# A change to a kernel

A Trainium2 kernel in Tile for eight cores. Each change is traced through the code before it is run; then its result is given, and at the end why.

## The inputs

From the reference program:

~~~python
D_MODEL = 2048
BATCH = 1
SEQ = 1024
DEPTH = 1
N_MIXERS = 4
MIX_WIDTH = D_MODEL
RMS_EPS = 1e-6
NEG_INF = -1e30
S5_GROUP = 16
S5_GROUPS = MIX_WIDTH // S5_GROUP
S5_STATE = 64
S5_DT_MIN = 1e-3
S5_DT_MAX = 1e-1
DIFF_HEADS = 16
DIFF_HEAD_DIM = MIX_WIDTH // (2 * DIFF_HEADS)
Q_BLOCK = 128
MOBA_HEADS = 16
MOBA_HEAD_DIM = MIX_WIDTH // MOBA_HEADS
MOBA_BLOCK = 256
MOBA_TOPK = 3
MOBA_Q_CHUNK = 16
SWA_Q_HEADS = 32
SWA_KV_HEADS = 4
SWA_HEAD_DIM = MIX_WIDTH // SWA_Q_HEADS
SWA_WINDOW = 128
kernel_name = 'hybrid_s5_diff_moba_swa_trunk'
_drawn_inputs = setup_float32
def setup_float32(seed: int = 0) -> dict:
    key = jax.random.key(0)
    ks = jax.random.split(key, 32)
    f32 = jnp.float32
    d, e = D_MODEL, MIX_WIDTH
    n_a, n_b, n_c, n_d = (_n_layers_of(0), _n_layers_of(1), _n_layers_of(2), _n_layers_of(3))
    g, p, c = S5_GROUPS, S5_STATE, S5_GROUP
    def nrm(k, shape, scale):
        return jax.random.normal(k, shape, f32) * scale
    swa_cols = SWA_Q_HEADS * SWA_HEAD_DIM + 2 * SWA_KV_HEADS * SWA_HEAD_DIM + e
    n_idx = jnp.arange(p, dtype=f32)
    return {
        'x': nrm(ks[0], (BATCH, SEQ, d), 1.0),
        'pre_norm': 1.0 + nrm(ks[1], (DEPTH, d), 0.02),
        'post_norm': 1.0 + nrm(ks[2], (DEPTH, d), 0.02),
        's5_w_in': nrm(ks[3], (n_a, d, 2 * e), d ** -0.5),
        's5_a_re': -0.5 + nrm(ks[4], (n_a, g, p), 0.01),
        's5_a_im': math.pi * n_idx + nrm(ks[5], (n_a, g, p), 0.01),
        's5_log_dt': jax.random.uniform(ks[6], (n_a, g), f32, math.log(S5_DT_MIN), math.log(S5_DT_MAX)),
        's5_b_re': nrm(ks[7], (n_a, g, p, c), (2 * c) ** -0.5),
        's5_b_im': nrm(ks[8], (n_a, g, p, c), (2 * c) ** -0.5),
        's5_c_re': nrm(ks[9], (n_a, g, c, p), 0.5),
        's5_c_im': nrm(ks[10], (n_a, g, c, p), 0.5),
        's5_d': nrm(ks[11], (n_a, e), 1.0),
        's5_w_glu': nrm(ks[12], (n_a, e, e), e ** -0.5),
        's5_b_glu': nrm(ks[13], (n_a, e), 0.01),
        's5_w_out': nrm(ks[14], (n_a, e, d), e ** -0.5),
        'diff_w_in': nrm(ks[15], (n_b, d, 4 * e), d ** -0.5),
        'diff_lq1': nrm(ks[16], (n_b, DIFF_HEAD_DIM), 0.1),
        'diff_lk1': nrm(ks[17], (n_b, DIFF_HEAD_DIM), 0.1),
        'diff_lq2': nrm(ks[18], (n_b, DIFF_HEAD_DIM), 0.1),
        'diff_lk2': nrm(ks[19], (n_b, DIFF_HEAD_DIM), 0.1),
        'diff_subln': 1.0 + nrm(ks[20], (n_b, 2 * DIFF_HEAD_DIM), 0.02),
        'diff_w_out': nrm(ks[21], (n_b, e, d), e ** -0.5),
        'moba_w_in': nrm(ks[22], (n_c, d, 4 * e), d ** -0.5),
        'moba_w_out': nrm(ks[23], (n_c, e, d), e ** -0.5),
        'swa_w_in': nrm(ks[24], (n_d, d, swa_cols), d ** -0.5),
        'swa_sinks': nrm(ks[25], (n_d, SWA_Q_HEADS), 0.5),
        'swa_w_out': nrm(ks[26], (n_d, e, d), e ** -0.5),
    }
def setup_float32(seed=0):
    import zlib
    import numpy as np
    out = dict(_drawn_inputs(seed))
    spreads = {}
    factors = {'post_norm': 3.904, 's5_a_re': 8.0, 's5_b_glu': 8.0}
    for name, (base, spread) in spreads.items():
        noise = np.random.default_rng([zlib.crc32(name.encode()), seed]).standard_normal(out[name].shape)
        drawn = base * np.exp(spread * noise) if base else spread * noise
        out[name] = jnp.asarray(drawn.astype(out[name].dtype))
    for name, factor in factors.items():
        out[name] = (out[name] * factor).astype(out[name].dtype)
    return out
def setup_inputs():
    return {k: jnp.asarray(v).astype(jnp.bfloat16) for k, v in setup_float32(0).items()}
~~~

## The kernel

This version passes the check below.

~~~python
import math
import ml_dtypes
import numpy as np
from concourse import bass, mybir
from concourse.libnrt import PhysicalAddress, get_dma_mask_from_physical, logical_to_physical_core_id
AF = mybir.ActivationFunctionType
OP = mybir.AluOpType
BF = mybir.dt.bfloat16
F32 = mybir.dt.float32
CORES = ("core_a", "core_b", "hbm")
GROUPS = [list(range(8))]
P = 128
EPS = 1e-6
MAGIC = 12582912.0
TWO_PI = 6.283185
N_LO = -7
PW = 129
PIECES = (1, 1, 2, 2, 2, 2, 2, 2, 2)
def input_shard_spec():
    return {
        "s5_a_re": (None, CORES, None),
        "s5_a_im": (None, CORES, None),
        "s5_log_dt": (None, CORES),
        "s5_b_re": (None, CORES, None, None),
        "s5_b_im": (None, CORES, None, None),
        "s5_c_re": (None, CORES, None, None),
        "s5_c_im": (None, CORES, None, None),
        "s5_d": (None, CORES),
        "s5_b_glu": (None, CORES),
        "post_norm": (None, CORES),
        "s5_w_glu": (None, None, CORES),
        "s5_w_out": (None, None, CORES),
    }
def _consts():
    i = np.arange(P)
    mask = (i[None, :] // 16 >= i[:, None] // 16).astype(np.float32)
    swap = np.zeros((P, P))
    swap[i, (i + 64) % P] = 1.0
    cb = np.concatenate([mask, swap], axis=1).astype(ml_dtypes.bfloat16)
    sg = np.where(i < 64, 1.0, -1.0)[:, None]
    cf = np.concatenate(
        [
            np.tile(np.arange(N_LO, N_LO + 16), (P, 1)),
            sg,
            -sg,
            TWO_PI * sg,
            np.full((P, 1), math.pi / 2),
            np.full((P, 1), EPS),
            np.full((P, 1), -0.5),
        ],
        axis=1,
    ).astype(np.float32)
    return np.eye(P).astype(ml_dtypes.bfloat16), cb, cf
def kernel(tc, ins, outs):
    nc = tc.nc
    with (
        tc.sbuf_pool(name="big", bufs=1) as big,
        tc.sbuf_pool(name="sm", bufs=1) as sm,
        tc.psum_pool(name="psum", bufs=1) as psum,
        tc.manual_schedule(),
    ):
        _body(tc, nc, ins, outs, big, sm, psum)
def _body(tc, nc, ins, outs, big, sm, psum):
    V, S, G, T, SY = nc.vector, nc.scalar, nc.gpsimd, nc.tensor, nc.sync
    def at(off, shape, dt, name):
        return big.tile(shape, dt, name=name, offset=off)
    def K(shape, dt, name, bufs=1):
        return sm.tile(shape, dt, name=name, tag=name, bufs=bufs)
    def ps(tag, bufs=1, dt=F32):
        return psum.tile([P, 512 if dt == F32 else 1024], dt, name=tag, tag=tag, bufs=bufs)
    def tt(out, a, b, op, eng=V):
        eng.tensor_tensor(out=out, in0=a, in1=b, op=op)
    def ts(out, a, s1, o0, s2=None, o1=OP.bypass, eng=V):
        if s2 is None:
            eng.tensor_scalar(out=out, in0=a, scalar1=s1, scalar2=None, op0=o0)
        else:
            eng.tensor_scalar(out=out, in0=a, scalar1=s1, scalar2=s2, op0=o0, op1=o1)
    def bc_in(ap, n):
        return ap.unsqueeze(2).to_broadcast([P, ap.shape[1], n])
    def bc_out(ap, n):
        return ap.unsqueeze(1).to_broadcast([P, n, ap.shape[1]])
    pid = SY.partition_id()
    id_np, cb_np, cf_np = _consts()
    id_d = nc.inline_tensor(id_np, name="id")
    cb_d = nc.inline_tensor(cb_np, name="cb")
    cf_d = nc.inline_tensor(cf_np, name="cf")
    w_u = at(0, [P, 16, 256], BF, "w_u")
    w_z = at(8192, [P, 16, 256], BF, "w_z")
    w_g = at(16384, [P, 16, 256], BF, "w_g")
    gT = at(24576, [P, 2, 1024], BF, "gT")
    sz = at(28672, [P, 2, 1024], BF, "sz")
    GA = 32768
    aw = at(GA, [P, 16, 128], F32, "aw")
    ar = at(GA + 8192, [P, 16, 128], F32, "ar")
    prod1 = at(GA + 16384, [P, 16, 128], BF, "prod1")
    prod2 = at(GA + 20480, [P, 16, 128], BF, "prod2")
    BtT = at(GA + 24576, [P, 16, 128], BF, "BtT")
    dD = at(GA + 28672, [P, 16, 128], BF, "dD")
    HA = 65536
    h_all, off = [], HA
    for i, n in enumerate(PIECES):
        w = n * 128 + (2 if i == len(PIECES) - 1 else 0)
        h_all.append(at(off, [P, 8, w], BF, f"h_all{i}"))
        off += 16 * w
    where = [(i, j) for i, n in enumerate(PIECES) for j in range(n)]
    SS = 99328
    x_own = at(SS, [P, 2048], BF, "x_own")
    h_mine = at(SS + 4096, [P, 2050], BF, "h_mine")
    UT = at(SS + 8256, [P, 16, 128], BF, "UT")
    COS = at(SS + 12352, [P, 16, 128], BF, "COS")
    SIN = at(SS + 16448, [P, 16, 128], BF, "SIN")
    ON = at(SS + 20544, [P, 16, 128], BF, "ON")
    O2 = at(SS + 24640, [P, 16, 128], BF, "O2")
    M0 = at(SS + 28736, [P, 16, 128], BF, "M0")
    Bt = [at(SS + 32832 + 3072 * q, [P, 8, 192], BF, f"Bt{q}") for q in range(2)]
    rhoT = at(SS + 38976, [P, 16, 128], F32, "rhoT")
    SW = SS + 47168
    XR = 157056
    xo = XR + 16384
    names = ("wP", "rP", "eP", "sP", "cP", "Pr", "Pi", "BB1", "BB2", "bt1", "bt2")
    wP, rP, eP, sP, cP, Pr, Pi, BB1, BB2, bt1, bt2 = (
        at(xo + 1024 * i, [P, 16, 16], BF if n.startswith("BB") else F32, n) for i, n in enumerate(names)
    )
    BC = at(xo + 11264, [P, 512], BF, "BC")
    C1 = at(xo + 12288, [P, 16, 16], BF, "C1")
    C2 = at(xo + 12800, [P, 16, 16], BF, "C2")
    Er = at(XR, [P, 16, 15, 16], BF, "Er")
    Ei = at(XR + 7680, [P, 16, 15, 16], BF, "Ei")
    BCn = at(GA + 16384, [16, 2, 64, 16], BF, "BCn")
    CC = at(xo + 14336, [P, 2, 128], BF, "CC")
    idt = K([P, 128], BF, "idt")
    cb = K([P, 256], BF, "cb")
    cf = K([P, 22], F32, "cf")
    kiot = K([P, 128], F32, "kiot")
    onest = K([P, 128], BF, "onest")
    ident, kio, ones = idt[:], kiot[:], onest[:]
    mask, swap = (cb[:, 128 * j : 128 * j + 128] for j in range(2))
    nvec = cf[:, 0:16]
    sg, nsg, tpisg, halfpi, epsc, mhalf = (cf[:, 16 + j : 17 + j] for j in range(6))
    prmr = K([16, 5, 128], BF, "prmr")
    prm = K([P, 80], F32, "prm")
    dtb = K([P, 16], BF, "dtb")
    gain_o = K([P, 256], BF, "gain_o")
    zero = K([P, 512], BF, "zero")
    V.memset(zero[:], 0.0)
    V.memset(onest[:], 1.0)
    S.dma_start(out=idt[:], in_=id_d[:])
    S.dma_start(out=prmr[:, 2], in_=ins["pre_norm"][0].rearrange("(k p) -> k p", p=P))
    for h, nm in enumerate(("s5_b_re", "s5_b_im")):
        S.dma_start(out=BCn[:, h], in_=ins[nm][0])
    S.dma_start(
        out=prmr[:, 3].rearrange("g (t c) -> g t c", t=8),
        in_=ins["s5_d"][0].rearrange("(g c) -> g c", c=16).unsqueeze(1).to_broadcast([16, 8, 16]),
    )
    S.dma_start(out=prmr[0:2, 4], in_=ins["s5_b_glu"][0].rearrange("(h p) -> h p", p=P))
    for j, nm in enumerate(("s5_a_re", "s5_a_im")):
        G.dma_start(
            out=prmr[:, j].rearrange("g (h p) -> g h p", h=2),
            in_=ins[nm][0].unsqueeze(1).to_broadcast([16, 2, 64]),
        )
    G.dma_start(out=dtb[:], in_=ins["s5_log_dt"][0:1, :].to_broadcast([P, 16]))
    G.iota(kiot[:], pattern=[[1, 128]], base=0, channel_multiplier=0, allow_small_or_imprecise_dtypes=True)
    xk = ins["x"][0].rearrange("(k t) d -> k t d", t=8)
    def load_own(lo, hi):
        SY.dma_start(
            out=x_own[:, lo:hi], in_=xk[:, bass.ds(pid, 1), lo:hi].rearrange("k o d -> k (o d)")
        )
    load_own(0, 256)
    load_own(256, 1024)
    wiv = ins["s5_w_in"][0].rearrange("(k p) n -> p k n", p=P)
    UQ = (0, 4, 6, 8, 11, 16)
    def load_u(q):
        k0, k1 = UQ[q], UQ[q + 1]
        SY.dma_start(out=w_u[:, k0:k1], in_=wiv[:, k0:k1, bass.ds(pid * 256, 256)])
    load_u(0)
    SY.dma_start(out=cf[:], in_=cf_d[:])
    def small(name, n=16):
        return K([P, n], F32, name)
    rho, v8, rA = small("rho"), small("v8"), small("rA", 8)
    lrdt, lrc, v, vr, tmp, mag1 = (small(n) for n in ("lrdt", "lrc", "v", "vr", "tmp", "mag1"))
    den, f1, f2, rden = (small(n) for n in ("den", "f1", "f2", "rden"))
    def square(hh):
        S.activation(
            gT[:, hh], x_own[:, 1024 * hh : 1024 * hh + 1024], AF.Square, accum_out=ssq[:, hh : hh + 1]
        )
    def prep_exponents():
        tt(lrdt[:], lr, dt[:], OP.mult)
        tt(v[:], li, dt[:], OP.mult)
        ts(lrc[:], lrdt[:], -10.0, OP.max)
        ts(v[:], v[:], 1.0 / (2 * math.pi), OP.mult)
        tt(eP[:], bc_in(lrc[:], 16), bc_out(nvec, 16), OP.mult)
        S.activation(eP[:], eP[:], AF.Exp)
        S.activation(mag1[:], lrdt[:], AF.Exp)
        S.activation(rho[:], lrc[:], AF.Exp, scale=8.0)
        square(0)
        ts(tmp[:], v[:], MAGIC, OP.add, MAGIC, OP.subtract)
        tt(den[:], lr, lr, OP.mult)
        tt(vr[:], v[:], tmp[:], OP.subtract)
        tt(f1[:], li, li, OP.mult)
        tt(wP[:], bc_in(vr[:], 16), bc_out(nvec, 16), OP.mult)
        ts(v8[:], vr[:], 8.0, OP.mult)
        ts(rP[:], wP[:], MAGIC, OP.add, MAGIC, OP.subtract)
        ts(tmp[:], v8[:], MAGIC, OP.add, MAGIC, OP.subtract)
        tt(rP[:], wP[:], rP[:], OP.subtract)
        S.activation(sP[:], rP[:], AF.Sin, scale=TWO_PI)
        S.activation(cP[:], rP[:], AF.Abs)
        S.activation(cP[:], cP[:], AF.Sin, scale=-TWO_PI, bias=halfpi)
        square(1)
        tt(v8[:], v8[:], tmp[:], OP.subtract)
        tt(den[:], den[:], f1[:], OP.add)
    def prep_powers():
        for lo, hi in ((-N_LO, 8 - N_LO), (0, -N_LO)):
            for src, dst in ((Pr, Er), (Pi, Ei)):
                S.activation(dst[:, :, lo:hi], src[:, :, lo:hi].unsqueeze(3).to_broadcast([P, 16, hi - lo, 16]), AF.Copy)
        abr, abi, fr, fi, f3, f4 = (small(n) for n in ("abr", "abi", "fr", "fi", "f3", "f4"))
        tt(abr[:], mag1[:], cP[:, :, 1 - N_LO], OP.mult)
        tt(abi[:], mag1[:], sP[:, :, 1 - N_LO], OP.mult)
        ts(abr[:], abr[:], -1.0, OP.add)
        tt(f2[:], abi[:], li, OP.mult)
        tt(f1[:], abr[:], lr, OP.mult)
        tt(f3[:], abi[:], lr, OP.mult)
        tt(f4[:], abr[:], li, OP.mult)
        tt(fr[:], f1[:], f2[:], OP.add)
        tt(fi[:], f3[:], f4[:], OP.subtract)
        tt(fr[:], fr[:], rden[:], OP.mult)
        tt(fi[:], fi[:], rden[:], OP.mult)
        nsfr, nsfi, nfi = (small(n) for n in ("nsfr", "nsfi", "nfi"))
        ts(nsfr[:], fr[:], nsg, OP.mult)
        ts(nsfi[:], fi[:], nsg, OP.mult)
        ts(nfi[:], fi[:], -1.0, OP.mult)
        return fr, nsfr, nsfi, nfi
    def wrap(g):
        ts(ar[:, g : g + 8], aw[:, g : g + 8], MAGIC, OP.add, MAGIC, OP.subtract)
    def prep_rot():
        G.tensor_copy(rhoT[:], bc_in(rho[:], 128))
        G.memset(rhoT[:, :, 127:128], 0.0)
        tt(dD[:], bc_out(ident, 16), bc_in(dcol, 128), OP.mult, G)
        S.activation(aw[:], ar[:], AF.Abs)
        S.activation(COS[:], aw[:], AF.Sin, scale=-TWO_PI, bias=halfpi)
        S.activation(SIN[:], ar[:], AF.Sin, scale=tpisg)
    def prep_b(c0, c1):
        for c in range(c0, c1):
            T.transpose(pb[:, 16 * c : 16 * c + 16], BCn[:, :, :, c].rearrange("g h p -> g (h p)"), ident[0:16, 0:16])
    def prep_c(pt):
        for hh in range(2):
            T.transpose(pt[:, 256 + 128 * hh : 384 + 128 * hh], CC[:, hh, :], ident)
    def copy_c():
        pt = ps("tr", 2, BF)
        prep_c(pt)
        V.tensor_copy(BC[:, 256:512], pt[:, 256:512])
    def copy_b(pt):
        V.tensor_copy(
            BC[:, 0:256].rearrange("p (g c) -> p g c", g=16), pt[:, 0:256].rearrange("p (c g) -> p g c", c=16)
        )
    def prep_bb(fr, nsfr, nsfi, nfi):
        pt = ps("tr", 2)
        T.matmul(pt[:], lhsT=swap, rhs=BC[:], start=True, stop=True)
        g3 = lambda a: a.rearrange("p (g c) -> p g c", g=16)
        B1, B2 = g3(BC[:, 0:256]), g3(pt[:, 0:256])
        tt(bt1[:], bc_in(fr[:], 16), B1, OP.mult)
        tt(bt2[:], bc_in(nsfi[:], 16), B2, OP.mult)
        tt(BB1[:], bt1[:], bt2[:], OP.add)
        tt(bt1[:], bc_in(nfi[:], 16), B1, OP.mult)
        tt(bt2[:], bc_in(nsfr[:], 16), B2, OP.mult)
        tt(BB2[:], bt1[:], bt2[:], OP.add)
        ts(C1[:], g3(BC[:, 256:512]), sg, OP.mult)
        ts(C2[:], g3(pt[:, 256:512]), -1.0, OP.mult)
    def table(out, c1, c2, n0, step, add=True):
        i0 = n0 - N_LO
        sl = slice(i0, i0 + 8) if step > 0 else slice(i0, i0 - 8 if i0 - 8 >= 0 else None, -1)
        v4 = [p_[:].rearrange("p g (t c) -> p g t c", t=8) for p_ in (prod1, prod2)]
        for o_, e_, c_ in ((v4[0], Er, c1), (v4[1], Ei, c2)):
            tt(o_, e_[:, :, sl], c_[:].unsqueeze(2).to_broadcast([P, 16, 8, 16]), OP.mult)
        if add:
            tt(out[:], prod1[:], prod2[:], OP.add)
    def prep_bt(q):
        pt = ps("tr", 2, BF)
        for j in range(8):
            T.transpose(pt[:, 128 * j : 128 * j + 128], BtT[:, 8 * q + j], ident)
        ptv = pt[:].rearrange("p (g s) -> p g s", g=8)
        S.activation(Bt[q][:, :, 64:192], ptv, AF.Copy)
        S.activation(Bt[q][:, :, 0:64], ptv[:, :, 64:128], AF.Copy)
    warm = ps("sc0")
    for n in [512] * 6 + [256]:
        T.matmul(warm[:, 0:n], lhsT=zero[:, 0:128], rhs=zero[:, 0:n], start=True, stop=True)
    jk = K([P, 1], F32, "jk")
    S.activation(jk[:], zero[:, 0:1], AF.Exp)
    pp = ps("acc2", 1, BF)
    pb = ps("sc1", 1, BF)
    gain_f = K([P, 16], F32, "gain_f")
    T.transpose(pp[:, 0:16], prmr[0:16, 2], ident[0:16, 0:16])
    V.tensor_copy(gain_f[:], pp[:, 0:16])
    lr, li, _, dcol = (prm[:, 16 * j : 16 * j + 16] for j in range(4))
    ssq = K([P, 2], F32, "ssq")
    ms = K([P, 1], F32, "ms")
    rst = K([P, 1], F32, "rst")
    dt = K([P, 16], F32, "dt")
    S.activation(dt[:], dtb[:], AF.Exp)
    bglh = K([P, 2], F32, "bglh")
    jg = K([P, 1], F32, "jg")
    xt = {}
    ppar = ps("sc0", 1, BF)
    def load_parameters(js, pt):
        for j, n in js:
            T.transpose(pt[:, 16 * j : 16 * j + n], prmr[0:n, j], ident[0:n, 0:n])
    def late_parameters():
        pt = ps("tr", 2, BF)
        load_parameters(((3, 16), (4, 2)), pt)
        V.tensor_copy(prm[:, 48:66], pt[:, 48:66])
        ts(bglh[:], prm[:, 64:66], 0.5, OP.mult, eng=G)
    def x_t(first, n, tag):
        xt[first] = ps(tag, 2 if tag == "tr" else 1, BF)
        for j in range(n):
            T.transpose(
                xt[first][:, 128 * j : 128 * j + 128], x_own[:, 128 * (first + j) : 128 * (first + j) + 128], ident
            )
    x_t(0, 1, "acc0")
    x_t(1, 1, "acc1")
    warm2 = ps("acc3")
    T.matmul(warm2[:, 0:480], lhsT=zero[:, 0:128], rhs=zero[:, 0:480], start=True, stop=True)
    prep_b(0, 5)
    x_t(2, 2, "acc2")
    x_t(4, 4, "tr")
    load_parameters(((0, 16), (1, 16)), ppar)
    prep_b(5, 16)
    def h_act(first, n):
        for j in (2, 3, 0, 1):
            k = first + j
            S.activation(
                h_mine[:, 128 * k : 128 * k + 128], xt[first][:, 128 * j : 128 * j + 128], AF.Copy,
                scale=gain_f[:, k : k + 1],
            )
    def h_dve(first, n):
        V.tensor_tensor(
            out=h_mine[:, 128 * first : 128 * (first + n)].rearrange("p (k c) -> p k c", k=n),
            in0=xt[first][:, 0 : 128 * n].rearrange("p (k c) -> p k c", k=n),
            in1=bc_in(gain_f[:, first : first + n], 128), op=OP.mult,
        )
    r_bc = K([P, 8, 128], BF, "r_bc")
    dR = K([P, 128], BF, "dR")
    r_own = K([P, 128], BF, "r_own")
    with tc.collective(
        replica_groups=GROUPS, shared_outs=[*(h[:] for h in h_all), r_bc[:]], sems=len(PIECES) + 1
    ) as cc:
        def share_r():
            pt = ps("sc0")
            T.matmul(pt[:, 0:128], lhsT=ones, rhs=dR[:], start=True, stop=True)
            V.tensor_copy(r_own[:], pt[:, 0:128])
            cc.remote_dma_broadcast_einops(
                r_bc[:], r_own[:], remote_sem=cc.sems[len(PIECES)], repeat="R p f -> S p R f"
            )
            cc.wait_inc(cc.sems[len(PIECES)], 16, acquire=[r_bc[:]])
        def send_h(i):
            k = sum(PIECES[:i])
            last = i == len(PIECES) - 1
            cc.remote_dma_broadcast_einops(
                h_all[i][:], h_mine[:, 128 * k : 128 * (k + PIECES[i]) + (2 if last else 0)],
                remote_sem=cc.sems[i], repeat="R p f -> S p R f",
            )
        h_dve(0, 1)
        send_h(0)
        h_dve(1, 1)
        send_h(1)
        h_dve(2, 2)
        send_h(2)
        V.memset(w_u[:, UQ[1], 0:1], 0.0)
        load_u(1)
        V.memset(x_own[:, 1024:1025], 0.0)
        load_own(1024, 2048)
        h_act(4, 4)
        V.tensor_copy(prm[:, 0:32], ppar[:, 0:32])
        up = [ps(f"acc{i}") for i in range(4)]
        hooks = {}
        def u_mm(k0, k1):
            for k in range(k0, k1):
                i, j = where[k]
                for t in range(8):
                    T.matmul(
                        up[t // 2][:, 256 * (t % 2) : 256 * (t % 2) + 256],
                        lhsT=h_all[i][:, t, 128 * j : 128 * j + 128],
                        rhs=w_u[:, k], start=(k == 0 and t % 2 == 0), stop=(k == 15),
                        skip_group_check=True,
                    )
                    if (k, t) in hooks:
                        hooks[k, t]()
        for i in range(3):
            cc.wait_inc(cc.sems[i], 16, acquire=[h_all[i][:]])
        u_mm(0, 4)
        x_t(8, 4, "tr")
        x_t(12, 4, "tr")
        prep_exponents()
        G.tensor_copy(jg[:], vr[:, 0:1])
        send_h(3)
        G.memset(w_u[:, UQ[2], 0:1], 0.0)
        load_u(2)
        G.tensor_copy(jg[:], den[:, 0:1])
        send_h(4)
        G.memset(w_u[:, UQ[3], 0:1], 0.0)
        load_u(3)
        SY.dma_start(out=cb[:], in_=cb_d[:])
        for lo, nm in ((0, "s5_c_re"), (64, "s5_c_im")):
            SY.dma_start(out=CC[:, :, lo : lo + 64], in_=ins[nm][0].rearrange("(h g) c p -> (g c) h p", h=2))
        copy_b(pb)
        V.reciprocal(rden[:], den[:])
        tt(aw[:, 0:8], bc_in(v8[:, 0:8], 128), bc_out(kio, 8), OP.mult, G)
        tt(aw[:, 8:16], bc_in(v8[:, 8:16], 128), bc_out(kio, 8), OP.mult, G)
        wrap(0)
        h_dve(8, 4)
        V.memset(w_u[:, UQ[4], 0:1], 0.0)
        load_u(4)
        send_h(5)
        send_h(6)
        tt(Pr[:], eP[:], cP[:], OP.mult)
        tt(Pi[:], eP[:], sP[:], OP.mult)
        tt(ms[:], ssq[:, 0:1], ssq[:, 1:2], OP.add)
        ts(ms[:], ms[:], 1.0 / 2048, OP.mult, EPS, OP.add)
        G.tensor_tensor(out=rst[:], in0=ms[:], in1=mhalf, op=OP.pow)
        h_dve(12, 4)
        send_h(7)
        wrap(8)
        V.tensor_copy(h_mine[:, 2048:2049], rst[:])
        tt(h_mine[:, 2049:2050], rst[:], h_mine[:, 2048:2049], OP.subtract)
        ts(dR[:], ident, rst[:], OP.mult)
        send_h(8)
        tt(ar[:, 0:8], aw[:, 0:8], ar[:, 0:8], OP.subtract, G)
        fs = prep_powers()
        G.memset(w_z[:, 0, 0:1], 0.0)
        tt(ar[:, 8:16], aw[:, 8:16], ar[:, 8:16], OP.subtract, G)
        for i in range(3, len(PIECES)):
            cc.wait_inc(cc.sems[i], 16, acquire=[h_all[i][:]])
        hooks[8, 0] = lambda: (copy_c(), late_parameters())
        hooks[8, 3] = share_r
        hooks[9, 2] = lambda: (prep_rot(), prep_bb(*fs), table(BtT, BB1, BB2, 7, -1), table(ON, C1, C2, -7, 1, False))
        hooks[14, 7] = lambda: prep_bt(0)
        u_mm(4, 16)
    for q in range(2):
        SY.dma_start(
            out=w_z[:, 8 * q : 8 * q + 8], in_=wiv[:, 8 * q : 8 * q + 8, bass.ds(pid * 256 + 2048, 256)]
        )
    wgv = ins["s5_w_glu"][0].rearrange("(k p) n -> p k n", p=P)
    for q in range(2):
        SY.dma_start(out=w_g[:, 8 * q : 8 * q + 8], in_=wgv[:, 8 * q : 8 * q + 8])
    SY.dma_start(out=gain_o[:], in_=ins["post_norm"][0:1, :].to_broadcast([P, 256]))
    w_o = at(0, [P, 16, 256], BF, "w_o")
    wov = ins["s5_w_out"][0].rearrange("(k p) n -> p k n", p=P)
    for q in range(2):
        SY.dma_start(out=w_o[:, 8 * q : 8 * q + 8], in_=wov[:, 8 * q : 8 * q + 8])
    pz = []
    def zmm():
        for i in range(4):
            ct, th = i // 2, i % 2
            pz.append(ps(("sc0", "acc0", "acc1", "sc1")[i]))
            for k in range(16):
                pi_, j = where[k]
                T.matmul(
                    pz[i][:], lhsT=w_z[:, k, 128 * ct : 128 * ct + 128],
                    rhs=h_all[pi_][:, 4 * th : 4 * th + 4, 128 * j : 128 * j + 128],
                    start=(k == 0), stop=(k == 15),
                )
                yield
    zg = zmm()
    def zf(n):
        for _ in range(n):
            next(zg, None)
    Ub = at(SS, [P, 16, 8, 16], BF, "Ub")
    hl = h_all[-1]
    HR = 128 * PIECES[-1]
    tt(rA[:], hl[:, :, HR], hl[:, :, HR + 1], OP.add)
    for t in range(8):
        src = up[t // 2][:, 256 * (t % 2) : 256 * (t % 2) + 256].rearrange("p (g c) -> p g c", g=16)
        if t in (6, 7):
            S.activation(Ub[:, :, t], src, AF.Copy, scale=rA[:, t : t + 1])
        else:
            ts(Ub[:, :, t], src, rA[:, t : t + 1], OP.mult)
    tt(ON[:], prod1[:], prod2[:], OP.add)
    for lo in (0, 64):
        SY.dma_start(out=O2[lo : lo + 64], in_=ON[64 - lo : 128 - lo])
    xres = [None] * 8
    def load_x(t, gated=False):
        xres[t] = at(XR + 4096 * t, [P, 2048], BF, f"xres{t}")
        if gated:
            G.memset(xres[t][:, 0:1], 0.0)
        SY.dma_start(out=xres[t][:], in_=xk[:, t])
    for t in range(6):
        load_x(t)
    def v3(a):
        return a.rearrange("p (g c) -> p g c", g=4)
    SA, SB, Qs, V1, V2 = (
        [at(SW + 1056 * (2 * i + b), [P, 514], BF, f"{n}{b}") for b in range(2)]
        for i, n in enumerate(("SA", "SB", "Qs", "V1", "V2"))
    )
    for b in range(2):
        V.memset(Qs[b][:, 0:1], 0.0)
    pys = {}
    def ut(q):
        pt = ps("tr", 2, BF)
        for j in range(8):
            T.transpose(pt[:, 128 * j : 128 * j + 128], Ub[:, 8 * q + j].rearrange("p t c -> p (t c)"), ident)
        V.tensor_copy(UT[:, 8 * q : 8 * q + 8], pt[:].rearrange("p (g c) -> p g c", g=8))
    def s_mm(q):
        for dst, lo, tag in ((SA, 64, "acc2"), (SB, 0, "acc3")):
            pa = ps(tag)
            for j in range(4):
                g = 4 * q + j
                T.matmul(
                    pa[:, 128 * j : 128 * j + 128], lhsT=Bt[g // 8][:, g % 8, lo : lo + 128], rhs=UT[:, g], start=True, stop=True
                )
            S.activation(dst[q % 2][:, 0:512], pa[:], AF.Copy)
    def m0_mm(q):
        gs = slice(4 * q, 4 * q + 4)
        pt = ps(("acc1", "sc1")[q % 2])
        for j in range(4):
            T.matmul(
                pt[:, 128 * j : 128 * j + 128], lhsT=BtT[:, 4 * q + j], rhs=ON[:, 4 * q + j],
                start=True, stop=True,
            )
        tt(M0[:, gs], v3(pt[:]), bc_out(mask, 4), OP.mult)
        tt(M0[:, gs], M0[:, gs], dD[:, gs], OP.add, G)
    def chain(q):
        gs = slice(4 * q, 4 * q + 4)
        b = q % 2
        t1, t2, qs = SA[b], SB[b], Qs[b]
        tt(v3(t1[:, 0:512]), v3(t1[:, 0:512]), COS[:, gs], OP.mult)
        tt(v3(t2[:, 0:512]), v3(t2[:, 0:512]), SIN[:, gs], OP.mult)
        tt(t1[:, 0:512], t1[:, 0:512], t2[:, 0:512], OP.add)
        V.tensor_tensor_scan(
            out=qs[:, 1:513], data0=t1[:, 0:512], data1=rhoT[:, gs].rearrange("p g c -> p (g c)"),
            initial=0.0, op0=OP.add, op1=OP.mult,
        )
        tt(v3(V1[b][:, 0:512]), v3(qs[:, 0:512]), COS[:, gs], OP.mult)
        tt(v3(V2[b][:, 0:512]), v3(qs[:, 0:512]), SIN[:, gs], OP.mult, G)
    def y_mm(q):
        b = q % 2
        py = ps("tr", 2)
        for j in range(4):
            g = 4 * q + j
            o = py[:, 128 * j : 128 * j + 128]
            T.matmul(o, lhsT=UT[:, g], rhs=M0[:, g], start=True, stop=False)
            T.matmul(o, lhsT=V1[b][:, 128 * j : 128 * j + 128], rhs=ON[:, g], start=False, stop=False)
            T.matmul(o, lhsT=V2[b][:, 128 * j : 128 * j + 128], rhs=O2[:, g], start=False, stop=True)
        S.activation(
            Yb[:, :, 64 * q : 64 * q + 64].rearrange("p t (g c) -> p g t c", g=4),
            py[:].rearrange("p (g t c) -> p g t c", g=4, t=8),
            AF.Gelu_apprx_tanh,
        )
    def gt_mm(cc, hf):
        pt = ps("tr", 2, BF)
        for t in range(8):
            T.transpose(pt[:, 128 * t : 128 * t + 128], Yb[:, t, 128 * hf : 128 * hf + 128], ident)
        V.tensor_copy(gT[:, hf, 0:512], pt[:, 0:512])
        S.activation(gT[:, hf, 512:1024], pt[:, 512:1024], AF.Copy)
        for th in range(2):
            cc.remote_dma_broadcast_einops(
                g_all[:, hf, th], gT[:, hf, 512 * th : 512 * th + 512],
                remote_sem=cc.sems[2 * hf + th], repeat="R p f -> S p R f",
            )
    zr, tz = {}, {}
    def z_scale(i):
        zr[i] = at(SS + 38976 + 1024 * i, [P, 512], BF, f"zr{i}")
        tt(zr[i][:], pz[i][:], r_bc[:, 4 * (i % 2) : 4 * (i % 2) + 4].rearrange("p t k -> p (t k)"), OP.mult)
    def z_tanh(i):
        tz[i] = at(SS + 43072 + 1024 * i, [P, 512], BF, f"tz{i}")
        S.activation(tz[i][:], zr[i][:], AF.Tanh, scale=0.5)
    def z_gate(i):
        ct, th = i // 2, i % 2
        s_ = sz[:, ct, 512 * th : 512 * th + 512]
        V.scalar_tensor_tensor(out=s_, in0=tz[i][:], scalar=1.0, in1=zr[i][:], op0=OP.add, op1=OP.mult)
        tt(s_, s_, gT[:, ct, 512 * th : 512 * th + 512], OP.mult)
    prep_bt(1)
    zf(14)
    ut(0)
    zf(3)
    ut(1)
    m0_mm(0)
    s_mm(0)
    m0_mm(1)
    zf(2)
    s_mm(1)
    S.activation(jk[:], zero[:, 0:1], AF.Gelu_apprx_tanh)
    chain(0)
    m0_mm(2)
    zf(2)
    m0_mm(3)
    zf(11)
    Yb = at(SS + 4096, [P, 8, 256], BF, "Yb")
    y_mm(0)
    chain(1)
    s_mm(2)
    zf(9)
    y_mm(1)
    zf(2)
    g_all = at(GA, [P, 2, 2, 8, 512], BF, "g_all")
    with tc.collective(replica_groups=GROUPS, shared_outs=[g_all[:]], sems=4) as cc:
        load_x(6, True)
        chain(2)
        s_mm(3)
        zf(3)
        gt_mm(cc, 0)
        chain(3)
        zf(4)
        y_mm(2)
        z_scale(0)
        zf(9)
        y_mm(3)
        S.activation(jk[:], zero[:, 0:1], AF.Tanh)
        zf(3)
        gt_mm(cc, 1)
        load_x(7, True)
        zf(64)
        for i in range(4):
            cc.wait_inc(cc.sems[i], 16, acquire=[g_all[:, i // 2, i % 2]])
    o_all = [at(SS + 32 * PW * t, [P, 8, PW], F32, f"o_all{t}") for t in range(8)]
    for t in range(8):
        G.memset(o_all[t][:].rearrange("p r c -> p (r c)"), 0.0)
    for i in range(1, 4):
        z_scale(i)
    for i in range(4):
        z_tanh(i)
    for i in range(4):
        z_gate(i)
    fts = [at(SS + 37152 + 4096 * b, [P, 2048], BF, f"fts{b}") for b in range(4)]
    sqs = [at(14336 + 512 * b, [P, 256], BF, f"sq{b}") for b in range(2)]
    def o_in(t, a, e):
        return o_all[t][:, a:e, 0:128].bitcast(BF)
    ov = outs[0][0].rearrange("(k t) d -> k t d", t=8)
    YW = (256, 256, 256, 128, 128)
    y2_all = [at(HA + 32 * sum(YW[:i]), [P, 8, 2, w], BF, f"y2_all{i}") for i, w in enumerate(YW)]
    y2 = [at(8192 + 4 * sum(YW[:i]), [P, 2, w], BF, f"y2_{i}") for i, w in enumerate(YW)]
    tgs = [at(12288 + 1024 * b, [P, 2, 256], BF, f"tg{b}") for b in range(2)]
    with tc.collective(replica_groups=GROUPS, shared_outs=[*(y[:] for y in y2_all), *(o[:] for o in o_all)], sems=13) as cc:
        pg = [ps(f"acc{i}") for i in (2, 3, 0, 1)] + [ps("tr", 2)]
        def gate_mm(hf, qt, lo=0, w=256, b=None):
            b = qt if b is None else b
            for ct in range(2):
                for r in range(8):
                    T.matmul(
                        pg[b][:, 256 * ct + lo : 256 * ct + lo + w],
                        lhsT=w_g[:, 2 * r + hf, 128 * ct : 128 * ct + 128],
                        rhs=g_all[:, hf, qt // 2, r, 256 * (qt % 2) + lo : 256 * (qt % 2) + lo + w],
                        start=(hf == 0 and r == 0 and ct == 0), stop=(hf == 1 and r == 7),
                        skip_group_check=True,
                    )
        def gate_out(i, qt, lo=0, w=256):
            tg = tgs[i % 2]
            for ct in range(2):
                c0 = 256 * ct + lo
                S.activation(
                    tg[:, ct, 0:w], pg[i][:, c0 : c0 + w], AF.Tanh, scale=0.5, bias=bglh[:, ct : ct + 1]
                )
            V.scalar_tensor_tensor(
                out=y2[i][:], in0=tg[:, :, 0:w], scalar=1.0,
                in1=sz[:, :, 256 * qt + lo : 256 * qt + lo + w], op0=OP.add, op1=OP.mult,
            )
            cc.remote_dma_broadcast_einops(
                y2_all[i][:], y2[i][:], remote_sem=cc.sems[i], repeat="R p h f -> S p R h f"
            )
        gate_mm(0, 0)
        gate_mm(0, 1)
        for qt in range(3):
            if qt == 2:
                gate_mm(0, qt)
            gate_mm(1, qt)
            gate_out(qt, qt)
        for i, lo in ((3, 0), (4, 128)):
            for hf in range(2):
                gate_mm(hf, 3, lo, 128, i)
            gate_out(i, 3, lo, 128)
        for i in range(5):
            cc.wait_inc(cc.sems[i], 16, acquire=[y2_all[i][:]])
        def out_mm(t):
            po = ps(("sc0", "sc1", "acc2", "acc3")[t % 4])
            yi, lo = (t // 2, 128 * (t % 2)) if t < 6 else (t - 3, 0)
            for r in range(8):
                for ct in range(2):
                    T.matmul(
                        po[:, 0:256],
                        lhsT=y2_all[yi][:, r, ct, lo : lo + 128],
                        rhs=w_o[:, 2 * r + ct],
                        start=(r == 0 and ct == 0), stop=(r == 7 and ct == 1),
                    )
            S.activation(sqs[t % 2][:], po[:, 0:256], AF.Square, scale=0.25, accum_out=o_all[t][:, 0, 128:129])
            V.scalar_tensor_tensor(
                out=o_all[t][:, 0, 0:128].bitcast(BF), in0=po[:, 0:256], scalar=0.25, in1=gain_o[:], op0=OP.mult, op1=OP.mult
            )
        def send(cc, t):
            for arm in tc.SwitchCoreId([mybir.EngineType.Pool], n=256):
                me = arm.logical % 8
                node = arm.node_id_4
                chip = arm.logical - me
                phys = [logical_to_physical_core_id(chip + r, node, trn_type="TRN2") for r in range(8)]
                to = PhysicalAddress.from_phys(phys[0], node_id=node)
                masks = [get_dma_mask_from_physical(ph, phys[0]) for ph in phys]
                if me == 0:
                    cc.wait_inc(
                        cc.sems[5 + t], sum(m.bit_count() for m in masks[1:]), acquire=[o_all[t][:, 1:8]]
                    )
                else:
                    cc.remote_dma(
                        o_all[t][:, me], o_all[t][:, 0], remote_sem=cc.sems[5 + t], pid=to.pnc, routing_id=to.rid,
                        dma_engine_mask=masks[me],
                    )
        rss = {}
        seen = K([P, 1], F32, "seen")
        SPLIT = 6
        def row_sum(t):
            ss = K([P, 1], F32, "ss", 2)
            rss[t] = K([P, 1], F32, "rs", 2)
            jr = K([P, 8], F32, "jr", 2)
            S.activation(jr[:], o_all[t][:, :, 128], AF.Copy, accum_out=ss[:])
            S.activation(rss[t][:], ss[:], AF.Sqrt, scale=1.0 / 2048, bias=epsc)
        def part(t, a, e):
            return fts[t % 4][:, 256 * a : 256 * e]
        def scaled(t, a, e, eng=V):
            out = part(t, a, e).rearrange("p (r c) -> p r c", r=e - a)
            if eng is S:
                S.activation(out, o_in(t, a, e), AF.Copy, scale=rss[t][:])
            else:
                ts(out, o_in(t, a, e), rss[t][:], OP.mult, eng=eng)
        def add(t, a, e, eng=V):
            tt(xres[t][:, 256 * a : 256 * e], part(t, a, e), xres[t][:, 256 * a : 256 * e], OP.add, eng)
        def store(*parts):
            with tc.If(pid == 0):
                for t, a, e in parts:
                    SY.dma_start(out=ov[:, t, 256 * a : 256 * e], in_=xres[t][:, 256 * a : 256 * e])
        for t in range(8):
            out_mm(t)
            send(cc, t)
            if t == 0:
                S.activation(jk[:], epsc, AF.Sqrt)
            if t >= 2:
                scaled(t - 2, SPLIT, 8, S)
                add(t - 2, 6, 8, G)
                add(t - 2, 0, 5)
            if t >= 1:
                row_sum(t - 1)
                V.tensor_copy(seen[:], o_all[t - 1][:, 7, 128:129])
                V.reciprocal(rss[t - 1][:], rss[t - 1][:])
            if t >= 2:
                add(t - 2, 5, 6)
                if t < 7:
                    store((t - 2, 0, 8))
            if t >= 1:
                scaled(t - 1, 0, SPLIT)
        scaled(6, SPLIT, 8, S)
        add(6, 6, 8, G)
        add(6, 0, 4)
        V.tensor_copy(seen[:], o_all[7][:, 7, 128:129])
        add(6, 4, 6)
        row_sum(7)
        V.reciprocal(rss[7][:], rss[7][:])
        scaled(7, 4, 6, S)
        scaled(7, 6, 8, S)
        scaled(7, 0, 4)
        add(7, 0, 4)
        add(7, 4, 6)
        add(7, 6, 8)
        store((5, 0, 5), (5, 5, 8), (6, 0, 4), (6, 4, 8), (7, 0, 4), (7, 4, 8))
~~~

## The check

Each version is built for the chip and then run in the instruction-level simulator with its race detector on. The run must end, and the outputs must be finite and agree with the reference within bounds. A version can fail by a data race, a semaphore race, a deadlock, NaN or inf, wrong values, a read of memory that it has not written, or a refusal by the build. The simulator fills memory that was never written with NaN and refuses most reads of bytes that still belong to an earlier tile. Tile gives a tile its slot at its first write; tiles of one tag take their slots in the order in which the code first writes them, while other ready work may be reordered; a deadlock over slots is found when the kernel is built.

## Change 1, to the kernel above

~~~diff
--- before.py
+++ after.py
@@ -205,7 +205,6 @@
         S.activation(sP[:], rP[:], AF.Sin, scale=TWO_PI)
         S.activation(cP[:], rP[:], AF.Abs)
         S.activation(cP[:], cP[:], AF.Sin, scale=-TWO_PI, bias=halfpi)
-        square(1)
         tt(v8[:], v8[:], tmp[:], OP.subtract)
         tt(den[:], den[:], f1[:], OP.add)
     def prep_powers():
@@ -365,8 +364,6 @@
         send_h(2)
         V.memset(w_u[:, UQ[1], 0:1], 0.0)
         load_u(1)
-        V.memset(x_own[:, 1024:1025], 0.0)
-        load_own(1024, 2048)
         h_act(4, 4)
         V.tensor_copy(prm[:, 0:32], ppar[:, 0:32])
         up = [ps(f"acc{i}") for i in range(4)]
@@ -386,20 +383,23 @@
         for i in range(3):
             cc.wait_inc(cc.sems[i], 16, acquire=[h_all[i][:]])
         u_mm(0, 4)
+        prep_exponents()
+        G.tensor_copy(jg[:], v[:, 0:1])
+        send_h(3)
+        G.memset(x_own[:, 1024:1025], 0.0)
+        load_own(1024, 2048)
+        G.memset(w_u[:, UQ[2], 0:1], 0.0)
+        load_u(2)
+        square(1)
+        cc.wait_inc(cc.sems[3], 16, acquire=[h_all[3][:]])
+        u_mm(4, 5)
         x_t(8, 4, "tr")
         x_t(12, 4, "tr")
-        prep_exponents()
-        G.tensor_copy(jg[:], vr[:, 0:1])
-        send_h(3)
-        G.memset(w_u[:, UQ[2], 0:1], 0.0)
-        load_u(2)
+        u_mm(5, 6)
         G.tensor_copy(jg[:], den[:, 0:1])
         send_h(4)
         G.memset(w_u[:, UQ[3], 0:1], 0.0)
         load_u(3)
-        SY.dma_start(out=cb[:], in_=cb_d[:])
-        for lo, nm in ((0, "s5_c_re"), (64, "s5_c_im")):
-            SY.dma_start(out=CC[:, :, lo : lo + 64], in_=ins[nm][0].rearrange("(h g) c p -> (g c) h p", h=2))
         copy_b(pb)
         V.reciprocal(rden[:], den[:])
         tt(aw[:, 0:8], bc_in(v8[:, 0:8], 128), bc_out(kio, 8), OP.mult, G)
@@ -409,6 +409,10 @@
         V.memset(w_u[:, UQ[4], 0:1], 0.0)
         load_u(4)
         send_h(5)
+        G.memset(cb[:, 0:1], 0.0)
+        SY.dma_start(out=cb[:], in_=cb_d[:])
+        for lo, nm in ((0, "s5_c_re"), (64, "s5_c_im")):
+            SY.dma_start(out=CC[:, :, lo : lo + 64], in_=ins[nm][0].rearrange("(h g) c p -> (g c) h p", h=2))
         send_h(6)
         tt(Pr[:], eP[:], cP[:], OP.mult)
         tt(Pi[:], eP[:], sP[:], OP.mult)
@@ -426,13 +430,13 @@
         fs = prep_powers()
         G.memset(w_z[:, 0, 0:1], 0.0)
         tt(ar[:, 8:16], aw[:, 8:16], ar[:, 8:16], OP.subtract, G)
-        for i in range(3, len(PIECES)):
+        for i in range(4, len(PIECES)):
             cc.wait_inc(cc.sems[i], 16, acquire=[h_all[i][:]])
         hooks[8, 0] = lambda: (copy_c(), late_parameters())
         hooks[8, 3] = share_r
         hooks[9, 2] = lambda: (prep_rot(), prep_bb(*fs), table(BtT, BB1, BB2, 7, -1), table(ON, C1, C2, -7, 1, False))
-        hooks[14, 7] = lambda: prep_bt(0)
-        u_mm(4, 16)
+        hooks[15, 3] = lambda: prep_bt(0)
+        u_mm(6, 16)
     for q in range(2):
         SY.dma_start(
             out=w_z[:, 8 * q : 8 * q + 8], in_=wiv[:, 8 * q : 8 * q + 8, bass.ds(pid * 256 + 2048, 256)]
~~~

### Trace

1. The hunks in order.
 - `prep_exponents` loses `square(1)`, which reads `x_own[:, 1024:2048]` and writes `gT[:, 1]` and `ssq[:, 1:2]`.
 - After `load_u(1)`, the V memset of `x_own[:, 1024:1025]` and `load_own(1024, 2048)` go.
 - After `u_mm(0, 4)`: `prep_exponents()` comes first, the `jg` copy reads `v` instead of `vr`, then `send_h(3)`, a G memset with the x_own load, `load_u(2)`, `square(1)`, a wait on `cc.sems[3]`, `u_mm(4, 5)`, `x_t(8)` and `x_t(12)` (tag "tr"), and `u_mm(5, 6)`.
 - The `cb` and `CC` loads leave the place after `load_u(3)`.
 - They return after `send_h(5)`, behind `G.memset(cb[:, 0:1], 0.0)`.
 - The late wait loop starts at 4, `prep_bt(0)` moves from hook (14,7) to (15,3), and the last call is `u_mm(6, 16)`.

2. Does anything read the second half of `x_own` before its later load? Block k covers columns 128k to 128k+127. The early calls are `x_t(0,1)`, `x_t(1,1)`, `x_t(2,2)` and `x_t(4,4)`, ending at column 1023. `square(0)` reads 0 to 1023. The remaining readers are `x_t(8,4)` (1024–1535), `x_t(12,4)` (1536–2047) and `square(1)` (1024–2047). All three stand below `load_own(1024, 2048)` in the text, so Tile records a read-after-write on that DMA. The memset of column 1024 stands before the load as a write-after-write. Column 1024 has no earlier access.

3. Is the new G memset legal and correctly gated? It targets SBUF bf16, one column, on Pool. Its gate is `G.tensor_copy(jg[:], v[:, 0:1])`; `v` is written by V in `tt(v[:], li, dt[:], OP.mult)` and then by the `ts` with 1/(2π), both above the copy in program order. `v` is not written again, so no later writer collides with the G read. `jg` is scratch, rewritten only by G with the `den` copy, a tracked pair.

4. `square(1)` now comes after the load. `ssq` is allocated well above, and both halves are read by `tt(ms[:], ssq[:, 0:1], ssq[:, 1:2], OP.add)`, which is still below. Its `gT[:, 1]` output is junk that `gt_mm` overwrites later. Could ACT stall in a circle here? `square(1)` waits for the SP load, which waits for the G memset, which waits for `send_h(3)`'s issue and `v`. `send_h(3)` needs `h_act(4, 4)`, four ACT instructions earlier in ACT's queue. `v` needs `dt` (an earlier ACT Exp) and `li` (the V copy of `ppar`). Nothing in that chain lies behind `square(1)`.

5. The early wait: `cc.wait_inc(cc.sems[3], 16, acquire=[h_all[3][:]])`. PIECES = (1,1,2,2,...), so `where[4]` = (3,0), `where[5]` = (3,1) and `where[6]` = (4,0). `send_h(3)` has k = 1+1+2 = 4 and sends `h_mine[:, 512:768]`, the blocks 4 and 5 that `h_act` fills in order 6,7,4,5. So `u_mm(4, 5)` reads `h_all[3][:, t, 0:128]` and `u_mm(5, 6)` reads `[..., 128:256]`, both acquired.

6. Is `cc.sems[3]` waited twice, or some semaphore not at all? Waits 0–2 are in the first loop, 3 here, and `range(4, 9)` gives 4–8. Each of the nine gets one wait of 16, and index 9 stays with `share_r`. The value and the set of increments on each are unchanged.

7. Can the early wait deadlock across eight cores? Whichever engine holds the wait, each core's `send_h(3)` is written before it, and needs local work: `h_act(4, 4)`, and the `jg` copy if it shares Pool's queue. Pool's earlier waits on 0–2 need sends 0–2, which stand before them on every core. So every core reaches `send_h(3)` without needing a peer's piece 3, and all sixteen counts arrive. On Pool, the x_own and `w_u` memsets also precede the wait, so the loads they gate are not held by it.

8. PE order: `u_mm(0,4)`, `u_mm(4,5)`, `x_t(8)`, `x_t(12)`, `u_mm(5,6)`, `u_mm(6,16)`. The weights `w_u[:, 4:6]` come from `load_u(1)`, UQ 4 to 6, gated by a V memset that is above and unchanged. `w_u[:, 6:8]` comes from `load_u(2)`, and later blocks from `load_u(3)` and `load_u(4)`, all written before `u_mm(6, 16)`. PE's `x_t(8)` waits on x_own, which does not wait on PE beyond the earlier parameter transposes.

9. Accumulation across the split: `start=(k == 0 and t % 2 == 0)` fires only in `u_mm(0, 4)`; at k = 15 `stop` fires. The transposes between use "tr" banks, not acc0–acc3. The Trainium skill's PSUM page says a `first_mm` clears only the bank it writes, and a narrow-output transpose likewise clears that bank's bits; so the partial sums keep theirs.

10. Slots of "tr" (two): x_t(4) slot 0, x_t(8) slot 1, x_t(12) slot 0, copy_c slot 1, late_parameters slot 0, prep_bb slot 1, prep_bt(0) slot 0, prep_bt(1) slot 1. x_t(12) needs `h_act(4,4)` finished; those ACT instructions precede `square(1)`. copy_c needs `h_dve(8,4)` done, and late_parameters needs `h_dve(12,4)`; both V instructions are written before the hooks. `h_dve(8,4)` stands behind `wrap(0)`, which needs `aw` from G, and G reaches it after the wait on sems[3] and `send_h(4)`. `send_h(4)` needs blocks 6 and 7 from `h_act`. No loop closes.

11. `u_mm` looks hooks up at call time. The dict is empty during `u_mm(4,5)` and `u_mm(5,6)`, and every key (8,0), (8,3), (9,2), (15,3) lies within 6..15. So each hook runs once.

12. `prep_bt(0)` at (15,3) reads `BtT`, built at (9,2), and writes `Bt[0]`, first read in `s_mm(0)`, below. Its ACT copies precede the Ub scalings on ACT, and the transposes they need are on PE ahead of the last five matmuls. V's `table` work does not wait for those matmuls, so no circle forms.

13. `cb` and `CC` arrive later: who reads first? `swap` in `prep_bb` at (9,2), `mask` in `m0_mm`, and `CC` in `copy_c` at (8,0). All are below the loads. The G memset of `cb[:, 0:1]` is the first write of that tile and orders the DMA behind it. SP's queue there is `load_u(4)` (V memset after `h_dve(8,4)`), then `cb`; Pool's memset follows `send_h(5)`, which waits on the same `h_dve(8,4)`. `h_dve(8,4)` needs `load_own(1024, 2048)`, earlier on SP, so SP is not blocked by its own later entry.

14. Weighing: no buffer gains a reader ahead of its writer, each semaphore keeps one wait, and no space changes. The riskiest new access is the `u_mm(4, 5)` read of `h_all[3]`, closed by `cc.wait_inc(cc.sems[3], 16, acquire=[h_all[3][:]])` after `send_h(3)`. The arithmetic is unchanged, so the version is expected to pass.

Verdict before the run: it passes the check (chance of passing: 88 in 100).

### Result

The version passed the check.

## Why change 1 passed

A near version read memory that it had not written, or went out of bounds:

~~~text
concourse.bass_interp.WorkerFailure: Worker process crashed during simulation: 1 (exit code 1), 2 (exit code 1), 3 (exit code 1), 4 (exit code 1), 5 (exit code 1), 6 (exit code 1), 7 (exit code 1), 8 (exit code 1)
Worker 1 raised RuntimeError: Attempt to read data for sbuf tensor x_own_127 (id: 26) accessed memory that's uninitialized
(The other workers' errors are in this exception's `raised`, and on stderr.)
~~~

From that version to this one:

~~~diff
--- before.py
+++ after.py
@@ -206,5 +206,4 @@
         S.activation(cP[:], rP[:], AF.Abs)
         S.activation(cP[:], cP[:], AF.Sin, scale=-TWO_PI, bias=halfpi)
-        square(1)
         tt(v8[:], v8[:], tmp[:], OP.subtract)
         tt(den[:], den[:], f1[:], OP.add)
@@ -385,9 +384,4 @@
             cc.wait_inc(cc.sems[i], 16, acquire=[h_all[i][:]])
         u_mm(0, 4)
-        cc.wait_inc(cc.sems[3], 16, acquire=[h_all[3][:]])
-        u_mm(4, 5)
-        x_t(8, 4, "tr")
-        x_t(12, 4, "tr")
-        u_mm(5, 6)
         prep_exponents()
         G.tensor_copy(jg[:], v[:, 0:1])
@@ -397,4 +391,10 @@
         G.memset(w_u[:, UQ[2], 0:1], 0.0)
         load_u(2)
+        square(1)
+        cc.wait_inc(cc.sems[3], 16, acquire=[h_all[3][:]])
+        u_mm(4, 5)
+        x_t(8, 4, "tr")
+        x_t(12, 4, "tr")
+        u_mm(5, 6)
         G.tensor_copy(jg[:], den[:, 0:1])
         send_h(4)
~~~

The place most easily broken is the second half of `x_own`. The change moves `load_own(1024, 2048)` below `u_mm(0, 4)` and `prep_exponents()`, so every reader of columns 1024 to 2047 must stand below the load. There are three: `x_t(8, 4, "tr")`, `x_t(12, 4, "tr")` and `square(1)`. In this version all three follow it, so each read depends on that DMA.

In the near version `square(1)` stood inside `prep_exponents()`, and both `x_t` calls stood before it, all above the load. Dependencies follow the traced order: a read traced before the write cannot wait for it, and those reads had no earlier writer of those columns to wait for. The message, "tensor x_own_127 ... accessed memory that's uninitialized", is that. It names no reader; likely it is the ACT `square(1)`.

In the passing kernel the same `square(1)` and `x_t` calls were safe because `load_own(1024, 2048)` stood before `h_act(4, 4)`.

The early `cc.wait_inc(cc.sems[3], ...)` is sound: by default it executes nothing and makes later reads and writes of `h_all[3]` wait for the 16 counts. `send_h(3)` precedes `u_mm(4, 5)` and needs only earlier work. The rules come from the code, the message and the settled facts on `wait_inc`.

On a chip. No chip run of this version is shown, and a pass in the simulator leaves that open.

The trace in hindsight. The forecast was right. Step 2 decided it: all three late readers of `x_own` stand below the load, the point on which the near version failed. Step 14 ranks the `h_all[3]` read as riskiest instead.

Step 10 is false in "G reaches it after the wait on sems[3]": by default `cc.wait_inc` executes nothing and holds no engine; later accesses to `h_all[3]` wait. Step 7 is false for the same reason in "Pool's earlier waits on 0–2": Pool holds no wait there, though its conclusion that no deadlock follows stands. Step 12 is false in "the last five matmuls": the hook runs after t = 3 of k = 15, so four remain (t = 4 to 7). Step 8 is false in "beyond the earlier parameter transposes": by step 4's own chain the load follows `send_h(3)`, which needs `h_act(4, 4)` and so the `x_t(4, 4, "tr")` transposes.

The pass settles the slot and wait doubts of steps 7 and 10 for the checker.

To carry over. When a load is moved later in a Tile kernel, list every reader of exactly those columns, including ones inside helper functions such as `prep_exponents`, and check that each is called after the load in the traced order.
